# A change to a kernel

A Trainium2 kernel in Tile for eight cores. Each change is traced through the code before it is run; then its result is given, and at the end why.

## The inputs

From the reference program:

~~~python
D_MODEL = 1024
BATCH = 1
SEQ = 512
DEPTH = 1
PLE_DIM = 256
ATTN_WIDTH = D_MODEL // 2
CONV_WIDTH = D_MODEL - ATTN_WIDTH
ATTN_HEAD_DIM = 64
N_ATTN_HEADS = ATTN_WIDTH // (2 * ATTN_HEAD_DIM)
ATTN_V_DIM = 2 * ATTN_HEAD_DIM
QK_COLS = N_ATTN_HEADS * 2 * ATTN_HEAD_DIM
V_COLS = N_ATTN_HEADS * ATTN_V_DIM
IN_COLS = 2 * QK_COLS + V_COLS + 2 * CONV_WIDTH
CONV_KERNEL = 31
ROPE_THETA = 10000.0
Q_BLOCK = 128
N_PEER_HEADS = 8
N_KEYS = 128
N_EXPERTS = N_KEYS * N_KEYS
PEER_TOPK = 16
PEER_QUERY_DIM = 256
PEER_HALF = PEER_QUERY_DIM // 2
PEER_CHUNK = 128
EPS = 1e-6
kernel_name = "hymba_conv_diffattn_peer_ple"
_drawn_inputs = setup_float32
def setup_float32(seed: int = 0) -> dict:
    key = jax.random.key(0)
    ks = jax.random.split(key, 24)
    f32 = jnp.float32
    nrm = lambda k, shape, s: jax.random.normal(k, shape, f32) * s
    gain = lambda k, shape: 1.0 + 0.02 * jax.random.normal(k, shape, f32)
    L, D = DEPTH, D_MODEL
    return {
        "x": nrm(ks[0], (BATCH, SEQ, D), 1.0),
        "p": nrm(ks[1], (DEPTH, BATCH, SEQ, PLE_DIM), 1.0),
        "attn_norm_g": gain(ks[2], (L, D)),
        "w_in": nrm(ks[3], (L, D, IN_COLS), D ** -0.5),
        "lambda_q1": nrm(ks[4], (L, ATTN_HEAD_DIM), 0.1),
        "lambda_k1": nrm(ks[5], (L, ATTN_HEAD_DIM), 0.1),
        "lambda_q2": nrm(ks[6], (L, ATTN_HEAD_DIM), 0.1),
        "lambda_k2": nrm(ks[7], (L, ATTN_HEAD_DIM), 0.1),
        "subln_g": gain(ks[8], (L, ATTN_V_DIM)),
        "conv_w": nrm(ks[9], (L, CONV_KERNEL, CONV_WIDTH), CONV_KERNEL ** -0.5),
        "conv_b": nrm(ks[10], (L, CONV_WIDTH), 0.02),
        "conv_ln_g": gain(ks[11], (L, CONV_WIDTH)),
        "conv_ln_b": nrm(ks[12], (L, CONV_WIDTH), 0.02),
        "w_out": nrm(ks[13], (L, D, D), D ** -0.5),
        "ffn_norm_g": gain(ks[14], (L, D)),
        "peer_wq": nrm(ks[15], (L, D, N_PEER_HEADS * PEER_QUERY_DIM), D ** -0.5),
        "peer_keys": nrm(ks[16], (L, 2, N_KEYS, PEER_HALF), PEER_HALF ** -0.5),
        "peer_u": nrm(ks[17], (L, N_EXPERTS, D), D ** -0.5),
        "peer_v": nrm(ks[18], (L, N_EXPERTS, D), N_PEER_HEADS ** -0.5),
        "ple_norm_g": gain(ks[19], (L, D)),
        "ple_w_gate": nrm(ks[20], (L, D, D), D ** -0.5),
        "ple_w_proj": nrm(ks[21], (L, PLE_DIM, D), PLE_DIM ** -0.5),
        "final_norm_g": gain(ks[22], (D,)),
    }
def setup_float32(seed=0):
    import zlib
    import numpy as np
    out = dict(_drawn_inputs(seed))
    spreads = {}
    factors = {'subln_g': 8.811,
     'conv_ln_g': 10.033,
     'conv_ln_b': 19.228,
     'ffn_norm_g': 7.935,
     'ple_norm_g': 200.0,
     'final_norm_g': 22.378}
    for name, (base, spread) in spreads.items():
        noise = np.random.default_rng([zlib.crc32(name.encode()), seed]).standard_normal(out[name].shape)
        drawn = base * np.exp(spread * noise) if base else spread * noise
        out[name] = __import__('jax').numpy.asarray(drawn.astype(out[name].dtype))
    for name, factor in factors.items():
        out[name] = (out[name] * factor).astype(out[name].dtype)
    return out
def setup_inputs():
    return {k: jnp.asarray(v).astype(jnp.bfloat16) for k, v in setup_float32(0).items()}
~~~

## The kernel

This version passes the check below. Parts that the changes do not touch are left out, as marked.

~~~python
import numpy as np
import ml_dtypes
import concourse.bass as bass
from concourse import mybir
AL = mybir.AluOpType
# ... lines 6 to 11 stand in the diff
EIGHT = ("core_a", "core_b", "hbm")
EPS = 1e-6
BIG = 1.0e30
def input_shard_spec():
    return {
        "conv_w": (None, None, EIGHT),
        "conv_b": (None, EIGHT),
        "peer_wq": (None, None, EIGHT),
        "peer_u": (None, EIGHT, None),
        "peer_v": (None, EIGHT, None),
    }
def _tables():
    bf = ml_dtypes.bfloat16
    d, half = 64, 32
# ... lines 26 to 33 stand in the diff
    sel = np.zeros((128, 2, 32), np.float32)
    for j in range(2):
# ... lines 36 to 50 stand in the diff
            for j in range(nj):
                codes.append(i * 16 + j)
    cu = np.concatenate([np.arange(128), np.array(codes)]).astype(np.uint32)
    cu = np.tile(cu[None], (128, 1))
    sc = np.zeros((2, 128, 3), np.float32)
# ... lines 56 to 71 stand in the diff
    def after(ins_, other):
        tc.add_manual_dep(ins_.ins, other.ins.name,
                          mybir.DependencyInfo(mybir.DependencyClass.Sync, mybir.DependencyReason.DATA),
                          reason="hold a bulk load back")
    queue = []
    def bulk(out, in_, hold=None):
        d = Y.dma_start(out=out, in_=in_)
        if hold is not None:
            after(d, hold)
        elif len(queue) >= 3:
            after(d, queue[-3])
        queue.append(d)
    def exch(dst, src, pattern, gather=False, **sizes):
        with tc.collective(replica_groups=RG, shared_outs=[dst], sems=1) as cc:
            kw = dict(repeat=pattern) if gather else dict(rearrange=pattern)
            inc = cc.remote_dma_broadcast_einops(dst, src, remote_sem=cc.sems[0], sizes=sizes or None, **kw)
            cc.wait_inc(cc.sems[0], inc, acquire=[dst])
    with tc.sbuf_pool(name="const", bufs=1) as cp, \
# ... lines 90 to 92 left out
        def pmm(name="mm", shape=(128, 512), dt=F32):
            return ps.tile(list(shape), dt, name=name, tag="mm", bufs=3)
        def ptp(shape, dt=BF):
            return ps.tile(list(shape), dt, name="tp", tag="tp", bufs=1)
        def put(shape, dt=BF):
            return ps.tile(list(shape), dt, name="ut", tag="ut", bufs=2)
        def psm(shape, dt=F32, name="sm"):
            return ps.tile(list(shape), dt, name=name, tag="acc", bufs=2)
        UT = bp.tile([128, 8, 2048], BF, name="UT")
        wo = bp.tile([128, 8, 1024], BF, name="wo", tag="wog")
        wq = bp.tile([128, 8, 256], BF, name="wq")
        kyT = cp.tile([128, 2, 128], BF, name="kyT")
        h1 = bp.tile([128, 2, 256], F32, name="h1")
        oT = bp.tile([128, 8, 32], BF, name="oT")
        yR = bp.tile([64, 8, 2, 32], BF, name="yR")
        mTs = [bp.tile([128, 4, 64], BF, name="mTs%d" % c) for c in range(2)]
# ... lines 109 to 128 stand in the diff
        lamv = cp.tile([128, 4, 64], BF, name="lamv")
        slg = cp.tile([128, 128], BF, name="slg")
        fing = cp.tile([128, 256], BF, name="fing")
        lam = cp.tile([128, 2], F32, name="lam")
        nlam = cp.tile([128, 1], F32, name="nlam")
# ... lines 134 to 139 stand in the diff
        V.memset(ones[:], 1.0)
        V.memset(onesb[:], 1.0)
        def pw(ms, nm):
            rs = cp.tile(list(ms.shape), F32, name="rs" + nm)
            P.tensor_tensor(rs[:], ms, mhalf[: ms.shape[0], : ms.shape[1]], AL.pow)
            return rs
        def rstd_from(ss, scale, nm):
            ms = cp.tile([ss.shape[0], ss.shape[1]], F32, name="ms" + nm)
            V.tensor_scalar(ms[:], ss, scale, EPS, AL.mult, AL.add)
            return pw(ms[:], nm)
        uv = ins["peer_u"][0].rearrange("(a p) f -> p a f", p=128)
        ur = [None] * 16
        def load_u(a, hold=None):
            ur[a] = bp.tile([128, 1024], BF, name="uv%d" % a, tag="uv", bufs=16)
            bulk(ur[a][:], uv[:, a], hold)
        ucount = [0]
        def ugrp(n, eng, deep=False):
            for _ in range(n):
                a = ucount[0]
                ucount[0] += 1
                pu = pmm("ut2", (128, 8, 128), BF) if deep and a % 2 else put([128, 8, 128])
                for k in range(8):
                    T.transpose(pu[:, k], ur[a][:, k * 128:(k + 1) * 128], ident)
                dst = UT[:, :, a * 128:(a + 1) * 128]
                if eng == "S" or (eng == "B" and a % 2):
                    S.copy(dst, pu[:])
                else:
                    V.tensor_copy(dst, pu[:])
# ... lines 168 to 234 stand in the diff
            mx = pa.tile([128, 4], F32, name="mx")
            zz = pa.tile([128, 4], F32, name="zz")
# ... lines 237 to 252 stand in the diff
                        pts[b // 2, hk] = put([128, 4, 256]) if b < 2 else pmm("pt", (128, 4, 256), BF)
                    for k in range(4):
                        kk = hk * 4 + k
                        T.transpose(pts[b // 2, hk][:, k, (b % 2) * 128:(b % 2) * 128 + 128], xs[:, b, kk * 128:(kk + 1) * 128], ident)
            def evac_x(hb, k):
                for hk in range(2):
                    kk = hk * 4 + k
                    dst, src = aT[:, kk, hb * 256:hb * 256 + 256], pts[hb, hk][:, k]
                    if hk:
# ... lines 262 to 375 stand in the diff
                dgp = pa.tile([128, 2, 128], BF, name="dgp", bufs=2)
                for c in range(2):
# ... lines 378 to 406 stand in the diff
            pst = psm([64, 2])
# ... lines 408 to 444 stand in the diff
            V.tensor_tensor(yn[:], yn[:], pbc[:, 1:2, :].to_broadcast([128, 4, 64]), AL.subtract)
            yz = pa.tile([128, 4, 64], F32, name="yz")
            V.tensor_tensor(yz[:], yn[:], lnT[:, 0:4, None].to_broadcast([128, 4, 64]), AL.mult)
            V.tensor_tensor(yz[:], yz[:], lnT[:, 4:8, None].to_broadcast([128, 4, 64]), AL.add)
            S.activation(yt[:], yz[:], AF.Tanh)
            yc = pa.tile([128, 4, 64], BF, name="yc")
            V.scalar_tensor_tensor(yc[:], yt[:], 1.0, yz[:], AL.add, AL.mult)
# ... lines 452 to 485 stand in the diff
                src = pht[c][:].rearrange("p b (q t) -> p q b t", q=4)
                dst = mTs[c][:].rearrange("p q (b t) -> p q b t", b=2)
                if c:
                    S.copy(dst, src)
                else:
                    V.tensor_copy(dst, src)
            with tc.collective(replica_groups=RG, shared_outs=[t[:] for t in mT], sems=4) as cc:
                incs = [cc.remote_dma_broadcast_einops(mT[i][:], mTs[i // 2][:, i % 2 * 2:i % 2 * 2 + 2], remote_sem=cc.sems[i], repeat="R p q t -> S p R q t") for i in range(4)]
                for i in range(4):
                    cc.wait_inc(cc.sems[i], incs[i], acquire=[mT[i][:]])
            pk = ptp([128, 256])
            for c in range(2):
                T.transpose(pk[:, c * 128:(c + 1) * 128], kyr[:, c], ident)
            V.tensor_copy(kyT[:].rearrange("p c n -> p (c n)"), pk[:])
            ugrp(4, "B", deep=True)
        with tc.sbuf_pool(name="pb", bufs=1, reuse_waits="tile") as pb:
# ... lines 502 to 509 left out
            pqs = [pmm("pq"), pmm("pq")]
            for mq in range(4):
                for c in range(2):
                    for i in range(mq * 2, mq * 2 + 2):
                        _, q, k = ks[i]
                        m_ = T.matmul(pqs[c][:].rearrange("p (j r i) -> p j r i", j=4, r=8), wq[:, k, c * 128:(c + 1) * 128], mvc[mq // 2][q], start=i == 0, stop=i == 7)
                        first = first or m_
            for c in range(2):
                for hb in range(2):
# ... lines 519 to 625 left out
            def onehots(ix, u):
# ... lines 627 to 630 left out
                V.tensor_tensor(oh2[:], iotE[:], ix[:, 1:2, ts_].to_broadcast([128, 128, 16]), AL.is_equal)
                V.tensor_tensor(oh2[:], oh2[:], ix[:, 2:3, ts_].to_broadcast([128, 128, 16]), AL.mult)
                return oh1, oh2
            def g_mm(Gs, u, oh, part):
                oh1, oh2 = oh
                for t0 in range(part * 8, part * 8 + 8, 4):
                    pg = put([128, 4, 128], F32)
                    for t in range(4):
                        T.matmul(pg[:, t], oh2[:, :, t0 + t], oh1[:, :, t0 + t], start=True, stop=True)
                    S.copy(Gs[:, :, u * 16 + t0:u * 16 + t0 + 4].rearrange("p e t -> p t e"), pg[:])
            Gr = []
            def send_g(Gs):
                g = pb.tile([128, 8, 16, 32], BF, name="Gr", bufs=2)
                exch(g[:].rearrange("p r e t -> p r (e t)"), Gs[:].rearrange("p (s e) t -> p s (e t)", s=8), "R p S f -> S p R f")
                Gr.append(g)
            topk_a(0)
            a_tile(0)
            ugrp(1, "S")
            a_tile(1)
            ugrp(1, "S")
            topk_b(0)
            a_tile(2)
            ugrp(1, "S")
            topk_a(1)
            a_tile(3)
            ugrp(1, "S")
            val0 = topk_c(0)
            topk_b(1)
            a_tile(4)
            ugrp(1, "S")
            a_tile(5)
            ix0 = send_ix(val0)
            ugrp(1, "S")
            a_tile(6)
            ugrp(1, "S")
            a_tile(7)
            a_tile(8)
            oa = onehots(ix0, 0)
            val1 = topk_c(1)
            ob = onehots(ix0, 1)
            a_tile(9)
            ix1 = send_ix(val1)
            Gs0 = pb.tile([128, 128, 32], BF, name="Gs", bufs=1)
            g_mm(Gs0, 0, oa, 0)
            a_tile(10)
# ... lines 676 to 683 left out
            ppt = ptp([128, 2, 64])
            for k in range(2):
                T.transpose(ppt[:, k], po[:, k * 128:(k + 1) * 128], ident[0:64, 0:64])
            pT2 = pb.tile([128, 2, 64], BF, name="pT2")
            S.copy(pT2[:], ppt[:])
# ... lines 689 to 694 left out
            pe_ = pmm("pe_", (128, 2, 256))
            for b in range(2):
                for k in range(2):
                    for dq in range(4):
                        T.matmul(pe_[dq * 32:dq * 32 + 32, b], pT2[:, k, b * 32:b * 32 + 32], wp[:, k, dq * 256:dq * 256 + 256],
                                 start=k == 0, stop=k == 1, tile_position=(0, dq * 32))
# ... lines 701 to 739 left out
            def reduce_y(j):
# ... lines 741 to 743 left out
                for dq in range(4):
                    src = yrr[j][dq // 2][:, dq % 2 * 256:dq % 2 * 256 + 256] if j == 3 else yrr[j][:, dq * 256:dq * 256 + 256]
# ... lines 746 to 793 left out
            def fin4(b):
# ... lines 795 to 803 left out
                with tc.collective(replica_groups=RG, shared_outs=[ogs[0][:], ogs[1][:]], sems=2) as cc:
                    incs = [cc.remote_dma_broadcast_einops(ogs[c][:], ofs[c][:], remote_sem=cc.sems[c], repeat="R p d -> S p R d") for c in range(2)]
# ... lines 806 to 846 left out
~~~

## The check

Each version is built for the chip and then run in the instruction-level simulator with its race detector on. The run must end, and the outputs must be finite and agree with the reference within bounds. A version can fail by a data race, a semaphore race, a deadlock, NaN or inf, wrong values, a read of memory that it has not written, or a refusal by the build. The simulator fills memory that was never written with NaN and refuses most reads of bytes that still belong to an earlier tile. Tile gives a tile its slot at its first write; tiles of one tag take their slots in the order in which the code first writes them, while other ready work may be reordered; a deadlock over slots is found when the kernel is built.

## Change 1, to the kernel above

~~~diff
--- before.py
+++ after.py
@@ -6,6 +6,7 @@
 AF = mybir.ActivationFunctionType
 BF = mybir.dt.bfloat16
 F32 = mybir.dt.float32
+F16 = mybir.dt.float16
 U32 = mybir.dt.uint32
 AX = mybir.AxisListType
 RG = [list(range(8))]
@@ -26,8 +27,8 @@
     inv = 1.0 / (10000.0 ** (np.arange(half, dtype=np.float32) * 2.0 / d))
     ang = np.arange(512, dtype=np.float32)[None, :] * inv[:, None].astype(np.float32)
     cos, sin = np.cos(ang), np.sin(ang)
-    cs = np.stack([np.tile(cos, (4, 1)), np.concatenate([-sin, sin, -sin, sin])], axis=1)
-    cs = cs.astype(np.float32)
+    tab = 16.0 * np.concatenate([cos, sin, -sin, np.ones((1, 512), np.float32)]).T
+    tab = tab.reshape(4, 128, 97).transpose(1, 0, 2).astype(np.float16)
     perm = np.zeros((128, 128), np.float32)
     for i in range(128):
         perm[i ^ 32, i] = 1.0
@@ -36,15 +37,14 @@
         for p in range(128):
             sel[p, j, j * 16 + p % 16] = 1.0
     ident = np.eye(128, dtype=np.float32)
-    id2 = np.concatenate([np.eye(64), np.eye(64)], axis=0)
     iot = np.tile(np.arange(128, dtype=np.float32)[None], (128, 1))
     ir = np.tile(np.repeat(np.arange(16, dtype=np.float32), 16)[None], (128, 1))
-    tri = np.where(np.arange(128)[None] <= np.arange(128)[:, None], 0.0, BIG)
+    tri = np.where(np.arange(128)[None] <= np.arange(128)[:, None], 0.0, -BIG)
     pair = np.zeros((128, 128), np.float32)
     for a in range(128):
         for b in range(128):
             pair[a, b] = 1.0 if a % 32 == b % 32 else 0.0
-    cb = np.concatenate([ident, perm, sel.reshape(128, 64), id2, iot, ir, tri, pair], axis=1).astype(bf)
+    cb = np.concatenate([ident, perm, tri, sel.reshape(128, 64), iot, ir, pair], axis=1).astype(bf)
     codes = []
     for i0, ni, nj in CAND:
         for i in range(i0, i0 + ni):
@@ -56,16 +56,16 @@
     for s in range(2):
         sc[s, :, 0] = s
         sc[s, :, 1] = 1 - s
-        sc[s, :, 2] = 0.0 if s else BIG
-    return cs, cb, cu, sc
+        sc[s, :, 2] = 0.0 if s else -BIG
+    return tab, cb, cu, sc
 CAND = [(0, 1, 16), (1, 1, 8), (2, 2, 5), (4, 4, 3), (8, 8, 1)]
 NC = sum(a * b for _, a, b in CAND)
 def kernel(tc, ins, outs):
     nc = tc.nc
     V, S, P, T, Y = nc.vector, nc.scalar, nc.gpsimd, nc.tensor, nc.sync
     ET = mybir.EngineType
-    cs_n, cb_n, cu_n, sc_n = _tables()
-    cs_d = nc.inline_tensor(cs_n, "t_cs")
+    tab_n, cb_n, cu_n, sc_n = _tables()
+    tab_d = nc.inline_tensor(tab_n, "t_tab")
     cb_d = nc.inline_tensor(cb_n, "t_cb")
     cu_d = nc.inline_tensor(cu_n, "t_cu")
     sc_d = nc.inline_tensor(sc_n, "t_sc")
@@ -109,20 +109,23 @@
         mT = [bp.tile([128, 8, 2, 64], BF, name="mT%d" % c) for c in range(4)]
         xo = bp.tile([128, 2, 256], BF, name="xo")
         iotE = bp.tile([128, 128, 16], BF, name="iotE")
-        cb = cp.tile([128, 1024], BF, name="cb")
+        cb = cp.tile([128, 960], BF, name="cb")
         cf = cp.tile([128, 256], F32, name="cf")
         cu = cp.tile([128, 128 + NC], U32, name="cu")
-        ident, perm, sel = cb[:, 0:128], cb[:, 128:256], cb[:, 256:320].rearrange("p (j t) -> p j t", j=2)
-        id2, iot, ir = cb[:, 320:384], cb[:, 384:512], cb[:, 512:768].rearrange("p (r k) -> p r k", r=16)
-        tri = cb[:, 768:896]
+        ident, perm, tri = cb[:, 0:128], cb[:, 128:256], cb[:, 256:384]
+        sel = cb[:, 384:448].rearrange("p (j t) -> p j t", j=2)
+        iot, ir = cb[:, 448:576], cb[:, 576:832].rearrange("p (r k) -> p r k", r=16)
+        id2 = cp.tile([128, 64], BF, name="id2")
+        wz = cp.tile([128, 256], BF, name="wz")
+        id16 = cp.tile([128, 128], F16, name="id16")
         pair, identf = cf[:, 0:128], cf[:, 128:256]
         ones = cp.tile([128, 128], F32, name="ones")
         onesb = cp.tile([128, 1], BF, name="onesb")
+        epst = cp.tile([128, 4], F32, name="epst")
         mhalf = cp.tile([128, 4], F32, name="mhalf")
         vrow = cp.tile([8, 128], BF, name="vrow")
         vrow2 = cp.tile([24, 128], BF, name="vrow2")
         junk0 = cp.tile([128, 4], F32, name="junk0")
-        epst = cp.tile([128, 1], F32, name="epst")
         gT = cp.tile([128, 32], F32, name="gT")
         lnT = gT[:, 24:32]
         gB = cp.tile([128, 2, 256], BF, name="gB")
@@ -134,6 +137,7 @@
         sc = cp.tile([128, 3], F32, name="sc")
         cbb = cp.tile([128, 1], BF, name="cbb")
         cbf = cp.tile([128, 1], F32, name="cbf")
+        V.memset(wz[:].bitcast(U32), 0)
         V.memset(mhalf[:], -0.5)
         V.memset(epst[:], EPS)
         V.memset(vrow2[:].bitcast(U32), 0)
@@ -168,67 +172,64 @@
         with tc.sbuf_pool(name="pa", bufs=1) as pa:
             xs = pa.tile([128, 4, 1024], BF, name="xs")
             W = pa.tile([128, 8, 512], BF, name="W")
-            cst = pa.tile([128, 2, 512], F32, name="cst")
-            mk = pa.tile([128, 2, 512], BF, name="mk")
-            U = pa.tile([128, 2, 286], BF, name="U")
-            V.memset(U[:].bitcast(U32), 0)
-            V.memset(mk[:, :, 256:512], 0.0)
+            tab = pa.tile([128, 4, 97], F16, name="tab")
+            tabx = pa.tile([128, 4, 257], F16, name="tabx")
+            ctr = pa.tile([128, 4, 257], F16, name="ctr")
+            mk = pa.tile([128, 512], BF, name="mk")
+            U = pa.tile([128, 544], BF, name="U")
             xv = ins["x"][0]
-            S.dma_start(out=cb[:, 0:256], in_=cb_d[:, 0:256])
+            for b in range(4):
+                Y.dma_start(out=xs[:, b], in_=xv[b * 128:b * 128 + 128, :])
+            S.dma_start(out=cb[:, 0:384], in_=cb_d[:, 0:384])
             S.dma_start(out=vrow[0:8], in_=ins["attn_norm_g"][0].rearrange("(k p) -> k p", p=128))
             S.activation(junk0[:], mhalf[:], AF.Square)
+            V.memset(U[:].bitcast(U32), 0)
+            s_pe = T.partition_id() % 2
+            s_dv = V.partition_id() % 2
+            warm = psm((128, 256), name="warm")
+            def keep_warm(n, src=None):
+                src = cb if src is None else src
+                for i in range(n):
+                    T.matmul(warm[:], src[:, 0:128], src[:, 0:256], start=True, stop=True)
+            keep_warm(7, wz)
             pv_ = ptp([128, 8])
             T.transpose(pv_[:], vrow[:], ident[0:8, 0:8])
-            warm = psm((128, 256), name="warm")
-            def keep_warm(n):
-                for i in range(n):
-                    T.matmul(warm[:], cb[:, 0:128], cb[:, 0:256], start=True, stop=True)
-            keep_warm(18)
             pid = Y.partition_id()
             s_ = pid % 2
             h_ = pid // 2
-            for b in range(4):
-                off = s_ * 256 + b * 128 if b < 2 else (1 - s_) * 256 + (b - 2) * 128
-                Y.dma_start(out=xs[:, b], in_=xv[bass.ds(off, 128), :])
             wv = ins["w_in"][0].rearrange("(k p) c -> p k c", p=128)
-            Y.dma_start(out=W[:, :, 128:256], in_=wv[:, :, bass.ds(h_ * 128 + 512, 128)])
-            Y.dma_start(out=W[:, :, 0:128], in_=wv[:, :, bass.ds(h_ * 128, 128)])
-            Y.dma_start(out=cst[:, :, 0:256], in_=cs_d[:, :, bass.ds(s_ * 256, 256)])
-            Y.dma_start(out=W[:, :, 448:512], in_=wv[:, :, bass.ds(pid * 64 + 2048, 64)])
-            Y.dma_start(out=W[:, :, 384:448], in_=wv[:, :, bass.ds(pid * 64 + 1536, 64)])
-            Y.dma_start(out=cst[:, :, 256:512], in_=cs_d[:, :, bass.ds((1 - s_) * 256, 256)])
-            Y.dma_start(out=sc[:], in_=sc_d[bass.ds(s_, 1), :, :].rearrange("o p b -> (o p) b"))
             Y.dma_start(out=vrow2[0:15], in_=ins["conv_w"][0].rearrange("k c -> (k c)")[0:1920].rearrange("(k p) -> k p", p=128))
             Y.dma_start(out=vrow2[15:16, 0:64], in_=ins["conv_w"][0, 30:31, :])
             Y.dma_start(out=vrow2[16:20], in_=ins["conv_ln_g"][0].rearrange("(k p) -> k p", p=128))
             Y.dma_start(out=vrow2[20:24], in_=ins["conv_ln_b"][0].rearrange("(k p) -> k p", p=128))
-            Y.dma_start(out=cb[:, 256:1024], in_=cb_d[:, 256:1024])
+            Y.dma_start(out=tab[:], in_=tab_d[:, :, :])
+            Y.dma_start(out=W[:, :, 128:256], in_=wv[:, :, bass.ds(h_ * 128 + 512, 128)])
+            Y.dma_start(out=W[:, :, 0:128], in_=wv[:, :, bass.ds(h_ * 128, 128)])
+            Y.dma_start(out=sc[:], in_=sc_d[bass.ds(s_, 1), :, :].rearrange("o p b -> (o p) b"))
+            Y.dma_start(out=W[:, :, 448:512], in_=wv[:, :, bass.ds(pid * 64 + 2048, 64)])
+            Y.dma_start(out=W[:, :, 384:448], in_=wv[:, :, bass.ds(pid * 64 + 1536, 64)])
             Y.dma_start(out=W[:, :, 256:384], in_=wv[:, :, bass.ds(h_ * 128 + 1024, 128)])
+            for i, n in enumerate(["lambda_q1", "lambda_k1", "lambda_q2", "lambda_k2"]):
+                Y.dma_start(out=lamv[:, i], in_=ins[n][0:1, :].to_broadcast([128, 64]))
+            Y.dma_start(out=slg[:], in_=ins["subln_g"][0:1, :].to_broadcast([128, 128]))
             Y.dma_start(out=cbb[0:64], in_=ins["conv_b"][0].rearrange("(c o) -> c o", o=1))
             Y.dma_start(out=cbb[64:128], in_=ins["conv_b"][0].rearrange("(c o) -> c o", o=1))
+            wov = ins["w_out"][0].rearrange("(k p) c -> p k c", p=128)
+            for k in range(4):
+                bulk(wo[:, k], wov[:, k])
             load_u(0)
-            load_u(1)
-            for i, n in enumerate(["ffn_norm_g", "ple_norm_g"]):
-                Y.dma_start(out=gB[:, i], in_=ins[n][0].rearrange("(q c) -> q c", q=4)[:, None, :].to_broadcast([4, 32, 256]))
-            load_u(2)
-            x2 = xv.rearrange("(b t) d -> t b d", b=2)
-            for dq in range(4):
-                Y.dma_start(out=xo[dq * 32:dq * 32 + 32], in_=x2[bass.ds(pid * 32, 32), :, dq * 256:dq * 256 + 256])
-            load_u(3)
-            wov = ins["w_out"][0].rearrange("(k p) c -> p k c", p=128)
-            for k in range(3):
-                bulk(wo[:, k], wov[:, k])
-            kyr = pa.tile([128, 2, 128], BF, name="kyr")
-            ss = pa.tile([128, 8], F32, name="ss")
+            ss = pa.tile([128, 4], F32, name="ss")
             msx = pa.tile([128, 4], F32, name="msx")
             rsx = pa.tile([128, 4], F32, name="rsx")
             junk = pa.tile([128, 1024], BF, name="junk")
             junk2 = pa.tile([128, 1024], BF, name="junk2")
             aT = pa.tile([128, 8, 512], BF, name="aT")
+            cs = pa.tile([128, 2, 512], F16, name="cs")
+            rr = pa.tile([128, 512], F16, name="rr")
+            u1 = pa.tile([128, 768], BF, name="u1")
+            u2 = pa.tile([128, 768], BF, name="u2")
             qk = pa.tile([128, 768], BF, name="qk")
-            zb = pa.tile([128, 768], BF, name="zb")
-            t1 = pa.tile([128, 768], F32, name="t1")
-            t2 = pa.tile([128, 768], F32, name="t2")
+            pccn = pa.tile([128, 512], F32, name="pccn")
             th = pa.tile([64, 512], F32, name="th")
             vt = pa.tile([128, 4, 128], BF, name="vt")
             D = pa.tile([128, 16, 64], BF, name="D")
@@ -237,16 +238,10 @@
             rz = pa.tile([128, 4], F32, name="rz")
             on = pa.tile([128, 2, 128], BF, name="on")
             ys = pa.tile([128, 256], BF, name="ys")
+            kyr = pa.tile([128, 2, 128], BF, name="kyr")
             pes = []
             pts = {}
             korder = (0, 4, 1, 5, 2, 6, 3, 7)
-            def finish_norm(b, two=False):
-                P.tensor_tensor(msx[:, b:b + 1], ss[:, b:b + 1], epst[:], AL.add)
-                if two:
-                    P.tensor_tensor(msx[:, b:b + 1], msx[:, b:b + 1], ss[:, b + 1:b + 2], AL.add)
-                P.tensor_tensor(rsx[:, b:b + 1], msx[:, b:b + 1], mhalf[:, 0:1], AL.pow)
-            def scale_x(b):
-                V.tensor_scalar(xs[:, b], xs[:, b], rsx[:, b:b + 1], None, AL.mult)
             def transpose_x(b):
                 for hk in range(2):
                     if b % 2 == 0:
@@ -262,114 +257,127 @@
                         S.activation(dst, src, AF.Copy, scale=gT[:, kk:kk + 1])
                     else:
                         V.tensor_scalar(dst, src, gT[:, kk:kk + 1], None, AL.mult)
-            def proj(out, c0, c1, t0, t1_, ks_=korder):
+            def sq_act(b):
+                S.activation(junk[:], xs[:, b], AF.Square, scale=0.03125, accum_out=ss[:, b:b + 1])
+            def sq_dve(b):
+                V.scalar_tensor_tensor(junk2[:], xs[:, b], 1.0 / 1024, xs[:, b], AL.mult, AL.mult, accum_out=ss[:, b:b + 1])
+            def norm_x(hb):
+                r = slice(hb * 2, hb * 2 + 2)
+                P.tensor_tensor(msx[:, r], ss[:, r], epst[:, 0:2], AL.add)
+                P.tensor_tensor(rsx[:, r], msx[:, r], mhalf[:, 0:2], AL.pow)
+            def proj(out, c0, c1, toks, ks_=korder):
                 for k in ks_:
-                    T.matmul(out, W[:, k, c0:c1], aT[:, k, t0:t1_], start=k == 0, stop=k == 7)
-            S.activation(junk[:], xs[:, 0], AF.Square, scale=0.03125, accum_out=ss[:, 0:1])
-            finish_norm(0)
+                    T.matmul(out, W[:, k, c0:c1], aT[:, k, toks], start=k == 0, stop=k == 7)
+            def tables(hb):
+                csP = put([128, 2, 256], F32)
+                for b in (2 * hb, 2 * hb + 1):
+                    V.tensor_scalar(ctr[:, b], tabx[:, b], rsx[:, b:b + 1], None, AL.mult)
+                    t = (b % 2) * 128
+                    for dst, lt in ((csP[:, 0, t:t + 128], ctr[:, b, 0:128]), (csP[:, 1, t:t + 128], ctr[:, b, 128:256]),
+                                    (rrP[:, b * 128:b * 128 + 128], ctr[:, b, 256:257].to_broadcast([128, 128]))):
+                        T.matmul(dst, lt, id16[:], start=True, stop=True)
+                S.copy(cs[:, :, hb * 256:hb * 256 + 256], csP[:])
+            def rot(tb, src, c0):
+                n = src.shape[-1]
+                V.tensor_tensor(u1[:, c0:c0 + n], src, tb[:, 0], AL.mult)
+                V.tensor_tensor(u2[:, c0:c0 + n], src, tb[:, 1], AL.mult)
+            def rope(out, c0):
+                n = out.shape[-1]
+                T.matmul(out, ident, u1[:, c0:c0 + n], start=True, stop=False)
+                T.matmul(out, perm, u2[:, c0:c0 + n], start=False, stop=True)
+                S.copy(qk[:, c0:c0 + n], out)
+            sq_act(0)
             V.tensor_copy(gT[:, 0:8], pv_[:])
-            V.scalar_tensor_tensor(junk2[:], xs[:, 1], 1.0 / 1024, xs[:, 1], AL.mult, AL.mult, accum_out=ss[:, 1:2])
-            finish_norm(1)
-            S.activation(junk[:], xs[:, 2], AF.Square, scale=0.03125, accum_out=ss[:, 2:3])
-            finish_norm(2)
-            scale_x(0)
-            transpose_x(0)
-            V.scalar_tensor_tensor(junk2[:, 0:512], xs[:, 3, 0:512], 1.0 / 1024, xs[:, 3, 0:512], AL.mult, AL.mult, accum_out=ss[:, 3:4])
-            S.activation(junk[:, 0:512], xs[:, 3, 512:1024], AF.Square, scale=0.03125, accum_out=ss[:, 4:5])
-            finish_norm(3, two=True)
-            for i, n in enumerate(["lambda_q1", "lambda_k1", "lambda_q2", "lambda_k2"]):
-                P.dma_start(out=lamv[:, i], in_=ins[n][0:1, :].to_broadcast([128, 64]))
-            P.dma_start(out=slg[:], in_=ins["subln_g"][0:1, :].to_broadcast([128, 128]))
-            scale_x(1)
-            transpose_x(1)
-            scale_x(2)
-            transpose_x(2)
-            pz1 = pmm("pz")
-            evac_x(0, 0)
-            evac_x(0, 1)
-            proj(pz1[:, 256:512], 128, 256, 0, 256, korder[0:4])
-            scale_x(3)
-            transpose_x(3)
-            evac_x(0, 2)
-            evac_x(0, 3)
-            proj(pz1[:, 256:512], 128, 256, 0, 256, korder[4:8])
-            proj(pz1[:, 0:256], 0, 128, 0, 256)
+            V.tensor_copy(id16[:], ident)
+            V.tensor_tensor(id2[:], ident[:, 0:64], ident[:, 64:128], AL.add)
+            sq_dve(1)
+            norm_x(0)
+            V.tensor_copy(tabx[:, :, 0:128].rearrange("p b (r i) -> p b r i", r=4), tab[:, :, None, 0:32].to_broadcast([128, 4, 4, 32]))
+            V.tensor_copy(tabx[:, :, 128:256].rearrange("p b (r i) -> p b r i", r=2), tab[:, :, None, 32:96].to_broadcast([128, 4, 2, 64]))
+            V.tensor_copy(tabx[:, :, 256:257], tab[:, :, 96:97])
+            for b in range(4):
+                transpose_x(b)
+            pv2 = ptp([128, 24])
+            T.transpose(pv2[:], vrow2[:], ident[0:24, 0:24])
+            for k in range(4):
+                evac_x(0, k)
+            S.activation(gT[:, 8:24], pv2[:, 0:16], AF.Copy, scale=0.03125)
+            S.activation(gT[:, 24:32], pv2[:, 16:24], AF.Copy, scale=0.5)
+            rrP = ptp([128, 512], F32)
+            pk = pmm("pk")
+            proj(pk[:, 0:256], 128, 256, slice(0, 256))
             for k in range(4):
                 evac_x(1, k)
-            pz2 = psm((128, 256), name="pz2")
-            proj(pz2[:], 128, 256, 256, 512)
-            S.activation(zb[:, 0:256], pz1[:, 0:256], AF.Copy, scale=-0.125)
-            S.copy(zb[:, 256:512], pz1[:, 256:512])
-            S.copy(zb[:, 512:768], pz2[:])
-            P.memset(mk[:, 0, 128:256], BIG)
-            P.memset(mk[:, 1, 0:128], 0.0)
-            P.tensor_copy(mk[:, 0, 0:128], tri)
-            P.tensor_copy(mk[:, 1, 128:256], tri)
-            V.tensor_scalar(mk[:, :, 256:512], mk[:, :, 256:512], sc[:, 2:3], None, AL.add)
-            V.scalar_tensor_tensor(t1[:, 0:256], pz1[:, 0:256], -0.125, cst[:, 0, 0:256], AL.mult, AL.mult)
-            V.tensor_tensor(t1[:, 256:512], pz1[:, 256:512], cst[:, 0, 0:256], AL.mult)
+            sq_dve(2)
+            sq_act(3)
+            norm_x(1)
+            tables(0)
+            proj(pk[:, 256:512], 128, 256, slice(256, 512))
+            rot(cs[:, :, 0:256], pk[:, 0:256], 256)
+            tables(1)
+            pq = psm((128, 256), name="pq")
+            proj(pq[:], 0, 128, bass.ds(s_pe * 256, 256))
+            P.tensor_tensor(D[:], id2[:, None, :].to_broadcast([128, 16, 64]), gT[:, 8:24, None].to_broadcast([128, 16, 64]), AL.mult)
+            P.memset(mk[:, 0:128], 0.0)
+            P.memset(mk[:, 256:384], 0.0)
+            P.tensor_scalar(mk[:, 256:384], mk[:, 256:384], sc[:, 2:3], None, AL.add)
+            P.tensor_scalar(mk[:, 128:256], tri, sc[:, 1:2], None, AL.mult)
+            P.tensor_scalar(mk[:, 384:512], tri, sc[:, 0:1], sc[:, 2:3], AL.mult, AL.add)
+            rot(cs[:, :, 256:512], pk[:, 256:512], 512)
+            rot(cs[:, :, bass.ds(s_dv * 256, 256)], pq[:], 0)
+            S.copy(rr[:], rrP[:])
+            rk = pmm("rk")
+            rope(rk[:, 0:256], 256)
             pcc = pmm("pcc")
-            proj(pcc[:], 384, 512, 0, 512, korder[0:2])
-            pr1 = pmm("pr")
-            T.matmul(pr1[:], perm, zb[:, 0:512], start=True, stop=True)
-            proj(pcc[:], 384, 512, 0, 512, korder[2:4])
-            pr2 = psm((128, 256), name="pr2")
-            T.matmul(pr2[:], perm, zb[:, 512:768], start=True, stop=True)
-            proj(pcc[:], 384, 512, 0, 512, korder[4:6])
-            pv2 = ptp([128, 24])
-            T.transpose(pv2[:], vrow2[:], ident[0:24, 0:24])
-            S.activation(gT[:, 8:24], pv2[:, 0:16], AF.Copy, scale=0.5)
-            P.tensor_tensor(D[:], id2[:, None, :].to_broadcast([128, 16, 64]), gT[:, 8:24, None].to_broadcast([128, 16, 64]), AL.mult)
-            proj(pcc[:], 384, 512, 0, 512, korder[6:8])
+            proj(pcc[:], 384, 512, slice(0, 512), korder[0:4])
+            rope(rk[:, 256:512], 512)
+            rq = psm((128, 256), name="rq")
+            rope(rq[:], 0)
+            proj(pcc[:], 384, 512, slice(0, 512), korder[4:8])
+            V.tensor_tensor(pccn[:], pcc[:], rr[:], AL.mult)
+            S.activation(th[:], pccn[64:128, :], AF.Tanh, scale=0.03125)
+            pvv = put((128, 4, 128), F32)
+            def v_mm(b):
+                for k in range(8):
+                    T.matmul(pvv[:, b], aT[:, k, b * 128:(b + 1) * 128], W[:, k, 256:384], start=k == 0, stop=k == 7)
+            def score_mm(b, c, tile):
+                T.matmul(tile[:, 0:384 + 128 * b], qk[c * 64:c * 64 + 64, b * 128:(b + 1) * 128], qk[c * 64:c * 64 + 64, 256:640 + 128 * b], start=True, stop=True)
+            def soft(b, c, tile):
+                i = b * 2 + c
+                n = 384 + 128 * b
+                sm = pa.tile([128, 512], F32, name="sm_", bufs=4)
+                V.tensor_tensor_reduce(sm[:, 0:n], tile[:, 0:n], mk[:, 512 - n:512] if b == 0 else mk[:], -0.125 / 256, 3.0e38, AL.add, AL.min, mx[:, i:i + 1])
+                pe = pa.tile([128, 512], BF, name="pe", bufs=4)
+                S.activation(pe[:, 0:n], sm[:, 0:n], AF.Exp, bias=mx[:, i:i + 1], scale=-1.0, accum_out=zz[:, i:i + 1])
+                pes.append(pe)
+            pS = [pmm("pS"), put([128, 512], F32), pmm("pS"), pmm("pS")]
+            for i in range(3):
+                score_mm(i // 2, i % 2, pS[i])
+            v_mm(0)
+            soft(0, 0, pS[0])
+            V.scalar_tensor_tensor(U[0:64, 30:542], th[:], 1.0, pccn[0:64, :], AL.add, AL.mult)
+            V.tensor_copy(U[64:128, 0:541], U[0:64, 1:542])
+            soft(0, 1, pS[1])
+            score_mm(1, 1, pS[3])
+            pyc = psm((128, 256), name="pyc")
+            for t in range(16):
+                for b in range(2):
+                    T.matmul(pyc[b * 64:b * 64 + 64, :], D[:, t], U[:, b * 256 + 2 * t:b * 256 + 2 * t + 256], start=t == 0, stop=t == 15)
+            soft(1, 0, pS[2])
+            soft(1, 1, pS[3])
             lj = pa.tile([128, 64], F32, name="lj")
             for i in range(2):
                 V.scalar_tensor_tensor(lj[:], lamv[:, 2 * i], 1.0, lamv[:, 2 * i + 1], AL.mult, AL.mult, accum_out=lam[:, i:i + 1])
             S.activation(lam[:], lam[:], AF.Exp)
             V.tensor_scalar(slg[:], slg[:], 0.8, None, AL.mult)
-            V.tensor_tensor(t2[:, 0:512].rearrange("p (a t) -> p a t", a=2), pr1[:].rearrange("p (a t) -> p a t", a=2),
-                            cst[:, 1, None, 0:256].to_broadcast([128, 2, 256]), AL.mult)
-            V.tensor_tensor(t1[:, 512:768], pz2[:], cst[:, 0, 256:512], AL.mult)
-            V.tensor_tensor(qk[:, 0:512], t1[:, 0:512], t2[:, 0:512], AL.add)
-            V.tensor_tensor(t2[:, 512:768], pr2[:], cst[:, 1, 256:512], AL.mult)
-            V.tensor_tensor(qk[:, 512:768], t1[:, 512:768], t2[:, 512:768], AL.add)
-            V.scalar_tensor_tensor(nlam[:], lam[:, 1:2], -0.2, lam[:, 0:1], AL.add, AL.subtract)
-            S.activation(th[:], pcc[64:128, :], AF.Tanh, scale=0.5)
-            S.activation(gT[:, 24:32], pv2[:, 16:24], AF.Copy, scale=0.5)
-            pvv = put((128, 4, 128), F32)
-            def v_mm(b):
-                for k in range(8):
-                    T.matmul(pvv[:, b], aT[:, k, b * 128:(b + 1) * 128], W[:, k, 256:384], start=k == 0, stop=k == 7)
-            v_mm(0)
-            def score_mm(b, c, tile):
-                T.matmul(tile[:], qk[c * 64:c * 64 + 64, b * 128:(b + 1) * 128], qk[c * 64:c * 64 + 64, 256:768], start=True, stop=True)
-            def soft(b, c, tile):
-                i = b * 2 + c
-                sm = pa.tile([128, 512], F32, name="sm_", bufs=4)
-                V.tensor_tensor_reduce(sm[:], tile[:], mk[:, b], 1.0, 3.0e38, AL.add, AL.min, mx[:, i:i + 1])
-                pe = pa.tile([128, 512], BF, name="pe", bufs=4)
-                S.activation(pe[:], sm[:], AF.Exp, bias=mx[:, i:i + 1], scale=-1.0, accum_out=zz[:, i:i + 1])
-                pes.append(pe)
-            V.scalar_tensor_tensor(U[0:64, :, 30:286], th[:].rearrange("p (b t) -> p b t", b=2), 1.0,
-                                   pcc[0:64, :].rearrange("p (b t) -> p b t", b=2), AL.add, AL.mult)
-            for b in range(2):
-                V.tensor_scalar(U[0:64, b, 0:30], U[0:64, 1 - b, 256:286], sc[0:64, b:b + 1], None, AL.mult)
-            V.tensor_copy(U[64:128, :, 0:285], U[0:64, :, 1:286])
-            pS = [pmm("pS"), put([128, 512], F32), pmm("pS"), pmm("pS")]
-            for i in range(3):
-                score_mm(i // 2, i % 2, pS[i])
-            v_mm(1)
-            score_mm(1, 1, pS[3])
-            pyc = psm((128, 256), name="pyc")
-            for t in range(16):
-                for b in range(2):
-                    T.matmul(pyc[b * 64:b * 64 + 64, :], D[:, t], U[:, b, 2 * t:2 * t + 256], start=t == 0, stop=t == 15)
-            for i in range(4):
-                soft(i // 2, i % 2, pS[i])
             V.tensor_copy(cbf[:], cbb[:])
             V.tensor_scalar(ys[:], pyc[:], cbf[:], None, AL.add)
             exch(yR[:], ys[:], "R (h p) (S i) -> S p R h i", h=2, S=8)
-            v_mm(2)
-            v_mm(3)
+            for k in range(4, 8):
+                bulk(wo[:, k], wov[:, k])
+            for b in range(1, 4):
+                v_mm(b)
+            V.scalar_tensor_tensor(nlam[:], lam[:, 1:2], -0.2, lam[:, 0:1], AL.add, AL.subtract)
             def combine(b):
                 V.reciprocal(rz[:, 2 * b:2 * b + 2], zz[:, 2 * b:2 * b + 2])
                 V.tensor_tensor(rz[:, 2 * b + 1:2 * b + 2], rz[:, 2 * b + 1:2 * b + 2], nlam[:], AL.mult)
@@ -378,29 +386,35 @@
                     V.tensor_scalar(dgp[:, c], ident, rz[:, 2 * b + c:2 * b + c + 1], None, AL.mult)
                 return dgp
             def tr_p(b, dgp, pT):
-                for kb in range(4):
+                for kb in range(3 + b):
                     for c in range(2):
                         T.matmul(pT[:, kb], pes[2 * b + c][:, kb * 128:(kb + 1) * 128], dgp[:, c], start=c == 0, stop=c == 1)
                 return pa.tile([128, 4, 128], BF, name="pcT", bufs=2)
             so = pa.tile([128, 2], F32, name="so")
+            mso = pa.tile([128, 2], F32, name="mso")
+            ro = pa.tile([128, 2], F32, name="ro")
             def pv_mm(b, pcT):
                 pO = pmm("pO", (128, 128))
-                for kb in range(4):
-                    T.matmul(pO[:], pcT[:, kb], vt[:, kb], start=kb == 0, stop=kb == 3)
-                S.activation(junk[:, b * 128:b * 128 + 128], pO[:], AF.Square, accum_out=so[:, b:b + 1])
+                for kb in range(3 + b):
+                    T.matmul(pO[:], pcT[:, kb], vt[:, kb], start=kb == 0, stop=kb == 2 + b)
+                S.activation(junk[:, b * 128:b * 128 + 128], pO[:], AF.Square, scale=128 ** -0.5, accum_out=so[:, b:b + 1])
+                P.tensor_tensor(mso[:, b:b + 1], so[:, b:b + 1], epst[:, 0:1], AL.add)
+                P.tensor_tensor(ro[:, b:b + 1], mso[:, b:b + 1], mhalf[:, 0:1], AL.pow)
                 return pO
             dg0 = combine(0)
             pT0 = ptp((128, 4, 128), F32)
             pcT0 = tr_p(0, dg0, pT0)
-            S.copy(vt[:], pvv[:])
+            V.tensor_tensor(vt[:], pvv[:], rsx[:, :, None].to_broadcast([128, 4, 128]), AL.mult)
             dg1 = combine(1)
-            S.copy(pcT0[:], pT0[:])
+            S.copy(pcT0[:, 0:3], pT0[:, 0:3])
             pT1 = pmm("pT1", (128, 4, 128))
             pcT1 = tr_p(1, dg1, pT1)
+            S.copy(pcT1[:], pT1[:])
+            pO0 = pv_mm(0, pcT0)
+            pO1 = pv_mm(1, pcT1)
             yF = pa.tile([128, 4, 2, 32], BF, name="yF")
-            got = V.tensor_copy(yF[0:64], yR[:, 0::2])
-            V.tensor_copy(yF[64:128, :, 0], yR[:, 1::2, 1])
-            V.tensor_copy(yF[64:128, :, 1], yR[:, 1::2, 0])
+            V.tensor_copy(yF[0:64], yR[:, 0::2])
+            V.tensor_copy(yF[64:128], yR[:, 1::2])
             yv = yF[:].rearrange("p k b i -> p k (b i)")
             yq = pa.tile([128, 4, 64], BF, name="yq")
             V.tensor_tensor(yq[:], yv, yv, AL.mult)
@@ -408,37 +422,36 @@
             for w, src in ((0, yv), (1, yq)):
                 for k in range(4):
                     T.matmul(pst[:, w:w + 1], src[:, k], onesb[:], start=k == 0, stop=k == 3)
-            pO0 = pv_mm(0, pcT0)
-            S.copy(pcT1[:], pT1[:])
-            for k in range(3, 8):
-                bulk(wo[:, k], wov[:, k], got if k == 3 else None)
-            for a in range(4, 7):
-                load_u(a)
-            bulk(kyr[:], ins["peer_keys"][0].rearrange("c n d -> n c d"))
-            pO1 = pv_mm(1, pcT1)
-            ugrp(2, "S")
+            oTs = pa.tile([128, 256], BF, name="oTs")
+            pTo = ptp([128, 256])
             st = pa.tile([64, 4], F32, name="st")
             V.tensor_scalar(st[:, 0:2], pst[:], 1.0 / 512, None, AL.mult)
             V.scalar_tensor_tensor(st[:, 2:3], st[:, 0:1], st[:, 0:1], st[:, 1:2], AL.mult, AL.subtract)
+            for b, pO in ((0, pO0), (1, pO1)):
+                V.scalar_tensor_tensor(on[:, b], pO[:], ro[:, b:b + 1], slg[:], AL.mult, AL.mult)
+                T.transpose(pTo[:, b * 128:b * 128 + 128], on[:, b], ident)
+            send = S.copy(oTs[:], pTo[:])
             rl = rstd_from(st[:, 2:3], -1.0, "ln")
-            ro = rstd_from(so[:], 1.0 / 128, "o")
-            V.tensor_copy(cf[:, 0:128], cb[:, 896:1024])
+            exch(oT[:], oTs[:], "R p (S i) -> S p R i", S=8)
+            Y.dma_start(out=cb[:, 384:960], in_=cb_d[:, 384:960])
+            x2 = xv.rearrange("(b t) d -> t b d", b=2)
+            for dq in range(4):
+                Y.dma_start(out=xo[dq * 32:dq * 32 + 32], in_=x2[bass.ds(pid * 32, 32), :, dq * 256:dq * 256 + 256])
+            for i, n in enumerate(["ffn_norm_g", "ple_norm_g"]):
+                Y.dma_start(out=gB[:, i], in_=ins[n][0].rearrange("(q c) -> q c", q=4)[:, None, :].to_broadcast([4, 32, 256]))
+            bulk(kyr[:], ins["peer_keys"][0].rearrange("c n d -> n c d"), send)
+            bulk(wq[:], ins["peer_wq"][0].rearrange("(k p) c -> p k c", p=128))
+            for a in range(1, 7):
+                load_u(a)
             V.tensor_copy(cf[:, 128:256], ident)
             dg = pa.tile([64, 2, 64], F32, name="dg")
             V.tensor_scalar(dg[:, 0], identf[0:64, 0:64], rl[:], None, AL.mult)
             V.tensor_scalar(dg[:, 1], dg[:, 0], st[:, 0:1], None, AL.mult)
+            warm = psm((128, 256), name="warm")
             pbc = psm([128, 2, 64])
             T.matmul(pbc[:].rearrange("p a t -> p (a t)"), ones[0:64, :], dg[:].rearrange("p a t -> p (a t)"), start=True, stop=True)
-            for b, pO in ((0, pO0), (1, pO1)):
-                V.scalar_tensor_tensor(on[:, b], pO[:], ro[:, b:b + 1], slg[:], AL.mult, AL.mult)
-            oTs = pa.tile([128, 256], BF, name="oTs")
-            pTo = ptp([128, 256])
-            T.transpose(pTo[:, 0:128], on[:, 0], ident)
-            T.transpose(pTo[:, 128:256], on[:, 1], ident)
-            S.copy(oTs[:], pTo[:])
-            warm = psm((128, 256), name="warm")
-            keep_warm(9)
-            exch(oT[:], oTs[:], "R p (S i) -> S p R i", S=8)
+            keep_warm(6)
+            V.tensor_copy(cf[:, 0:128], cb[:, 832:960])
             yn = pa.tile([128, 4, 64], F32, name="yn")
             yt = pa.tile([128, 4, 64], F32, name="yt")
             V.tensor_tensor(yn[:], yv, pbc[:, 0:1, :].to_broadcast([128, 4, 64]), AL.mult)
@@ -452,34 +465,34 @@
             ugrp(2, "B")
             P.tensor_copy(iotE[:], iot[:, :, None].to_broadcast([128, 128, 16]))
             oTv = oT[:].rearrange("p (h s) i -> p h (s i)", s=2)
-            first_ph = None
             phs = [pmm("ph", (128, 256)) for b in range(2)]
+            for b in range(2):
+                T.matmul(phs[b][:], ident, xo[:, b], start=True, stop=False)
             for kh in range(2):
                 for b in range(2):
                     for k in range(kh * 4, kh * 4 + 4):
                         lt = oTv[:, k] if k < 4 else yc[:, k - 4]
                         for dq in range(4):
-                            m_ = T.matmul(phs[b][dq * 32:dq * 32 + 32, :], lt[:, b * 32:b * 32 + 32], wo[:, k, dq * 256:dq * 256 + 256],
-                                          start=k == 0, stop=k == 7, tile_position=(0, dq * 32))
-                            first_ph = first_ph or m_
-            bulk(wq[:], ins["peer_wq"][0].rearrange("(k p) c -> p k c", p=128), first_ph)
+                            T.matmul(phs[b][dq * 32:dq * 32 + 32, :], lt[:, b * 32:b * 32 + 32], wo[:, k, dq * 256:dq * 256 + 256],
+                                     start=False, stop=k == 7, tile_position=(0, dq * 32))
             bulk(cu[:], cu_d[:, :])
             for a in range(7, 9):
                 load_u(a)
             sh = pa.tile([128, 2], F32, name="sh")
             hn = pa.tile([128, 2, 256], BF, name="hn")
+            rh = []
+            pss = psm([128, 2])
             for b in range(2):
-                V.tensor_tensor(h1[:, b], phs[b][:], xo[:, b], AL.add)
-                V.scalar_tensor_tensor(junk[:, b * 256:b * 256 + 256], h1[:, b], 1.0, h1[:, b], AL.mult, AL.mult, accum_out=sh[:, b:b + 1])
-            pss = psm([128, 2])
-            T.matmul(pss[:], pair, sh[:], start=True, stop=True)
-            V.tensor_tensor(hn[:, 0], h1[:, 0], gB[:, 0], AL.mult)
-            rh = rstd_from(pss[:], 1.0 / 1024, "h")
-            V.tensor_tensor(hn[:, 1], h1[:, 1], gB[:, 0], AL.mult)
+                S.activation(junk[:, b * 256:b * 256 + 256], phs[b][:], AF.Square, scale=0.03125, accum_out=sh[:, b:b + 1])
+                T.matmul(pss[:, b:b + 1], pair, sh[:, b:b + 1], start=True, stop=True)
+                V.tensor_tensor(hn[:, b], phs[b][:], gB[:, 0], AL.mult)
+                rh.append(rstd_from(pss[:, b:b + 1], 1.0, "h%d" % b))
+            for b in range(2):
+                V.tensor_copy(h1[:, b], phs[b][:])
             drh = pa.tile([128, 2, 128], BF, name="drh")
             pht = [pmm("pht", (128, 2, 128)) for c in range(2)]
             for b in range(2):
-                V.tensor_scalar(drh[:, b], ident, rh[:, b:b + 1], None, AL.mult)
+                V.tensor_scalar(drh[:, b], ident, rh[b][:], None, AL.mult)
             for c in range(2):
                 for b in range(2):
                     T.matmul(pht[c][:, b], hn[:, b, c * 128:(c + 1) * 128], drh[:, b], start=True, stop=True)
~~~

### Trace

1. Inventory, in the diff's order.
- `F16` is added.
- `_tables`: `cs` becomes `tab` [128,4,97] fp16, scaled by 16. `tri` and `sc[...,2]` change sign. `cb` has 960 columns.
- const pool: `cb` is re-sliced; `id2`, `wz` and `id16` are new, and `epst` is widened.
- Front: `x` is loaded in natural order. `tabx`, `ctr`, a flat `mk` and a flat `U` [128,544] are new. Loads are reordered and early `load_u` calls move later.
- Body: unnormalised projections, `tables`, `rot`, `rope`, `pccn`, `soft` with n = 384+128b, and a one-piece convolution. Tags: ut, mm, acc, tp.
- Combine and PV run over 3+b key blocks; `vt` is scaled by `rsx`. `ugrp(2, "S")` is removed. `send` holds `kyr`. `warm` is requested before `pbc`.
- Tail: identity matmul into `phs`, and statistics per `b`.

2. `cb` layout: 128+128+128+64+128+256+128 = 960. `sel` is 384:448, `iot` 448:576, `ir` 576:832, pair 832:960. Early readers use only 0:384, which the first ScalarE DMA brings. `iotE` and `cf` read later columns after the second load in the text, so the tile dependency covers them. `keep_warm(7, wz)` reads a tile that the added memset fills.

3. Rotary signs: `tabx` 128:256 holds [sin, -sin] twice. Row i<32 needs -sin·z[i+32]. `perm` fetches `u2[i+32]` = z[i+32]·(-sin), which is right. Row i+32 fetches z[i]·sin, also right. `matmul(dst, ctr, id16)` turns [token, dim] into [dim, token], both operands fp16.

4. Does the factor 16 cancel? q and k carry 16 each, and `-0.125 / 256` removes 256. The gate input is 16g, and Tanh scale 0.03125 gives g/2. The conv value is 16u(1+tanh)·w/32 = u·sigmoid·w, through `scale=0.03125` on `gT[:, 8:24]`. The ones column gives `rr` = 16·`rsx`. V takes plain `rsx`. Every factor cancels.

5. Mask, s=0: b=0 uses `mk[:, 128:512]` against keys 0:384: tri, -BIG, then tri·0 + (-BIG). b=1 uses 0, tri, masked, masked. s=1: b=0 gives 0, 0, tri; b=1 gives 0, 0, 0, tri. All are causal. With the negative scale applied to the sum, the masked entries become large and positive, so they lose the minimum and exp gives 0. `pe` columns 384:512 for b=0 are unwritten; `tr_p` stops at kb=2 there, the copy takes `pT0[:, 0:3]`, and `pv_mm` also stops at kb=2. No stale block is read.

6. Convolution: the last tap pair has t=15, b=1, columns 286:542 of 544. `U[0:64, 30:542]` is data, 0:30 is the memset zero, and column 541 of the upper half is zero. In range. The removed swap in `yF` matches natural token order, since `h` is now the real half on both parities.

7. PSUM slots.
- ut (2): `pts[0,*]`, `csP` twice, `pS[1]`, `pvv`. The first pair goes after `evac_x(0, k)`, and each `csP` after its copy to `cs`.
- mm (3): `pts[1,*]`, `pk`, `rk`, `pcc`, then `pS` three times; `rk` needs only `evac_x(1, k)`.
- acc (2): `warm`, `pq`, `rq`, `pyc`, `pst`, `pbc`, `warm`. `rq` takes the first `warm`'s place after seven matmuls.
- tp (1): `pv_`, `pv2`, `rrP`, `pT0`, `pTo`. `rrP` is freed by `S.copy(rr[:], rrP[:])`, which precedes `pT0`.
- `rrP` and `csP` are one 2 KiB bank each. No cycle appears.

8. `phs`: `T.matmul(phs[b][:], ident, xo[:, b], start=True, stop=False)` writes all four quadrants and sets their bits, as the Trainium skill's PSUM page describes. The quadrant matmuls with `start=False` then add. Each `phs` has its own bank. `pss` is written by two complete groups; a second `start` clears bits, not the column 0 data.

9. Space: `pa` loses 4096+1024+56+1536+3072+3072 = 12856 bytes plus the smaller `ss`, and gains 776+2056+2056+2048+1024+1536+1536+2048 = 13080. The const pool grows by under 1 KiB. The total cannot be formed from the printed lines.

10. Does every block of `UT` still get a writer? `ugrp` takes `a = ucount[0]`, increments it, and writes `UT[:, :, a * 128:(a + 1) * 128]`. There are 16 blocks in 2048 columns. Before the change the first pool called 2 ("S") + 2 ("B") + 4 (deep) = 8, groups 0 to 7. The second pool prints seven `ugrp(1, "S")` calls, after tiles 0, 1, 2, 3, 4, 5 and 6, making 15. One more group was therefore done by a line left out. More than one group there would index `ur[16]`, outside a list of 16.

11. After the change `ugrp(2, "S")` is gone and no added line calls `ugrp`. The first pool now does groups 0 to 5: 0 and 1 at `ugrp(2, "B")`, 2 to 5 at the deep call. The seven printed calls do seven more, making 13. The one unchanged group makes 14. The count ends at 14, leaving `UT[:, :, 1792:2048]` without a writer. `ugrp` has no catch-up in its body.

12. Could an unseen line make up the number? A call whose count depends on `ucount[0]` would, but none is printed. The readers of `UT`, in `a_tile`, are left out as well. Calls run from tile 0 past tile 10, and all 16384 experts over eight cores need 2048 columns. By tile 8 thirteen or so groups exist, so early tiles are safe and only the last two blocks are exposed.

13. Loads: `load_u(0)`, then 1 to 6, then 7 and 8, cover the same indices as before. `ur[0]` and `ur[1]` exist before the first remaining `ugrp`. The DMA hold on `send` depends on the attention result alone, which needs neither `kyr` nor `wq`. No cycle.

14. Weighing: arithmetic, masks, slots and accumulation flags hold in the printed lines. The one open count is the transposed expert matrix, two groups short. If the left-out call is a fixed number, tiles 14 and 15 would read `UT` columns that nothing wrote, on every schedule. The forecast is a read of unwritten memory, with doubt left by the hidden caller.

Verdict before the run: it reads memory that it has not written, or goes out of bounds (chance of passing: 42 in 100).

### Result

The version read memory that it had not written, or went out of bounds.

~~~text
concourse.bass_interp.WorkerFailure: Worker process crashed during simulation: 1 (exit code 1), 2 (exit code 1), 3 (exit code 1), 4 (exit code 1), 5 (exit code 1), 6 (exit code 1), 7 (exit code 1), 8 (exit code 1)
Worker 1 raised RuntimeError: Attempt to read data for sbuf tensor UT_105 (id: 6) accessed memory that's uninitialized
(The other workers' errors are in this exception's `raised`, and on stderr.)
~~~

## Trying a fix

Step 11 finds the fault: `UT_105` is `UT`, and the removed `ugrp(2, "S")` likely leaves columns 1792 to 2047 unwritten. Two groups must return before the pool ends. At its old place only `ur[0]` exists; `ugrp(2, "B")` stands after `load_u(1)` to `load_u(6)`.

~~~diff
--- before.py
+++ after.py
@@ -463,5 +463,5 @@
             yc = pa.tile([128, 4, 64], BF, name="yc")
             V.scalar_tensor_tensor(yc[:], yt[:], 1.0, yz[:], AL.add, AL.mult)
-            ugrp(2, "B")
+            ugrp(4, "B")
             P.tensor_copy(iotE[:], iot[:, :, None].to_broadcast([128, 128, 16]))
             oTv = oT[:].rearrange("p (h s) i -> p h (s i)", s=2)
~~~

Groups 0 to 3 now come from the widened call and 4 to 7 from the deep call, so the second pool starts at group 8 as in the passing kernel. Each `put` slot is freed by its own copy, no tile is added, and `ur[0]` to `ur[7]` are loaded earlier in the text. What remains is a value error in the new arithmetic, or a race, that the first fault hid. Chance of passing: 86 in 100.

The patched version passed the check.

The run confirms that two more groups before the second pool complete the kernel; the patched version was not run on a chip. The patch cures the fault. It gives up part of the change: the first pool again does eight groups, all four of `ugrp(4, "B")` traced before the `phs` matmuls. "must return before the pool ends" is too strong, as `ucount` runs on into the second pool. "No tile is added" is true only of slots: each of the two added passes asks `put` for one more tile of tag `ut`. The columns named rested on a left-out call, as "likely" says.

## Why change 1 failed

Each pass of `ugrp` fills one block of 128 columns, and a block without a pass is read as it stands. The rule comes from the check: a matmul's read of SBUF that was never written is refused, whatever the schedule. Before the change the deleted call had kept the total at one pass for each block.

On a chip the results would be wrong too (not run): with one unseen pass, nothing transposes the last two `ur` tiles into `UT`, so those expert columns would be computed from whatever SBUF held.

The trace in hindsight. Steps 10 and 11 decided it, and their counts hold when recounted: 8 + 7 printed passes before the change, 6 + 7 after it, and one unseen pass in both.

Steps 10 to 12 rested on left-out lines. The result and the repair support their count, since two more passes were enough and no unseen call had made up the number. Step 9 left `mso` and `ro`, 8 bytes per partition each, out of its gains and the space total open; the run reached simulation, so space was no obstacle. The patched version keeps the arithmetic, masks and slots that steps 3 to 8 went through, and passes with them.

To carry over. When a change removes or moves a call that advances a shared counter, such as `ugrp` with `ucount`, add up all the calls left and compare the sum with the number of blocks that the destination tile holds.
